# A change to a kernel

A Trainium2 kernel in Tile. Each change is traced through the code before it is run; then its result is given, and at the end why.

## The inputs

From the reference program:

~~~python
D_MODEL = 1024
BATCH = 1
SEQ = 1024
DEPTH = 1
MIX_WIDTH = D_MODEL
GDN_WIDTH = MIX_WIDTH // 2
GDN_HEAD_DIM = 64
GDN_HEADS = GDN_WIDTH // GDN_HEAD_DIM
GDN_CHUNK = 64
CONV_K = 5
SGU_WIDTH = MIX_WIDTH - GDN_WIDTH
SGU_GROUPS = 4
SGU_GROUP_DIM = SGU_WIDTH // SGU_GROUPS
SGU_CHUNK = 128
FF_DIM = 4 * D_MODEL
EPS = 1e-6
SPLIT_SIZES = (GDN_WIDTH, GDN_WIDTH, GDN_WIDTH, GDN_WIDTH,
               GDN_HEADS, GDN_HEADS, GDN_HEADS, GDN_HEADS,
               SGU_WIDTH, SGU_WIDTH)
SPLIT_POINTS = tuple(int(s) for s in np.cumsum(SPLIT_SIZES)[:-1])
IN_COLS = sum(SPLIT_SIZES)
kernel_name = "hybrid_gdn_sgu_encoder_block"
_first_inputs = setup_inputs
_narrow_inputs = setup_inputs
~~~

The reference program's inputs, by name, type and shape:

~~~text
x: float32 [1, 1024, 1024]
norm_mix: float32 [1, 1024]
w_in: float32 [1, 1024, 3104]
conv_w: float32 [1, 5, 1536]
a_log_fwd: float32 [1, 8]
dt_bias_fwd: float32 [1, 8]
a_log_bwd: float32 [1, 8]
dt_bias_bwd: float32 [1, 8]
gdn_norm: float32 [1, 64]
sgu_v_norm: float32 [1, 4, 128]
sgu_w: float32 [1, 4, 128, 128]
sgu_b: float32 [1, 4, 128]
sgu_out_norm: float32 [1, 4, 128]
w_out: float32 [1, 1024, 1024]
norm_ffn: float32 [1, 1024]
w_ff1: float32 [1, 1024, 4096]
w_ff2: float32 [1, 4096, 1024]
norm_final: float32 [1024]
~~~

## The kernel

This version passes the check below. Parts that the changes do not touch are left out, as marked.

~~~python
import math
from contextlib import ExitStack
import numpy as np
import concourse.bass as bass
import concourse.tile as tile
from concourse import mybir
from concourse._compat import with_exitstack
F32 = mybir.dt.float32
F32R = mybir.dt.float32r
I32 = mybir.dt.int32
AF = mybir.ActivationFunctionType
ALU = mybir.AluOpType
AX = mybir.AxisListType
PSUM = bass.MemoryType.PSUM
DRAM = bass.MemoryType.DRAM
P = 128
S = 1024
D = 1024
NT = D // P
NB = S // P
NH = 8
DH = 64
NPAIR = NH // 2
NF = 32
EPS = 1e-6
class Lane:
    def __init__(self, name=''):
        self.name = name
        self.q, self.cost, self.ready = [], None, 0.0
    def head(self):
        while self.q:
            gen, at = self.q[0]
            if self.cost is None:
                self.ready = max(self.ready, at)
                self.cost = next(gen, None)
            while callable(self.cost) and self.cost():
                self.cost = next(gen, None)
            if self.cost is not None:
                break
            self.q.pop(0)
        return self.cost
class Kern:
    AHEAD = 4.0
    URGENT = ("chunk0", "chunk1", "scan")
    BEHIND = ("main", "g0", "g1", "g2")
    def __init__(self, tc, ctx, a, out):
        self.tc, self.nc, self.ctx, self.a, self.out = tc, tc.nc, ctx, a, out
        self.t = dict(pe=0.0, dve=0.0, act=0.0, pool=0.0)
        self.end = 0.0
        self.after = None
        self.lanes = {k: Lane(k) for k in ("scan", "norm", "gate", "chunk0", "chunk1", "prep", "conv", "conv0", "conv1", "l0", "l1", "l2", "g0", "g1", "g2", "sgu", "sgo", "mix")}
    def side(self, lane, *gens):
        self.lanes[lane].q += [(g, self.end) for g in gens]
    def tick(self, cost, ready, chain=True):
        w, end = cost.split(), ready
        for e, c in zip(w[::2], w[1::2]):
            if e == "lat":
                end = ready = ready + float(c)
                continue
            self.t[e] = max(self.t[e], ready) + float(c)
            end = max(end, self.t[e] + 0.2)
            if chain or e == "pe":
                ready = self.t[e] + 0.2
        return end
    def step(self, lane, chain=True):
        self.end = lane.ready = self.tick(lane.cost, lane.ready, chain)
        gen = lane.q[0][0]
        with ExitStack() as st:
            if lane.name in self.URGENT:
                st.enter_context(self.tc.high_priority(offset=100))
            if self.after is not None and lane.name in self.BEHIND:
                st.enter_context(self.tc.issue_after(self.after.ins))
            lane.cost = next(gen, None)
        if lane.cost is None:
            lane.q.pop(0)
    def start(self, lane):
        e = lane.cost.split()[0]
        if e in ("pe", "lat"):
            return lane.ready
        return max(lane.ready if lane.ready > self.t[e] else 0.0, self.t[e] - self.AHEAD)
# ... lines 81 to 99 left out
    def idle(self, *lanes):
        return lambda: not any(self.lanes[k].head() for k in lanes)
    def pool(self, name, bufs=1, ctx=None, **kw):
        return (ctx or self.ctx).enter_context(self.tc.tile_pool(name=name, bufs=bufs, **kw))
    def rsqrt(self, out, in_, scale=1.0, mul=1.0):
        nc = self.nc
        nc.gpsimd.tensor_scalar(in_, in_, scale / mul ** 2, EPS / mul ** 2, ALU.mult, ALU.add)
        nc.gpsimd.tensor_tensor(out, in_, self.mhalf.broadcast_to(list(out.shape)), ALU.pow)
    def mm3(self, ps, lh, ll, rh, rl, start, stop):
        mm = self.nc.tensor.matmul
        mm(ps, lh, rh, start=start, stop=False)
        mm(ps, lh, rl, start=False, stop=False)
        mm(ps, ll, rh, start=False, stop=stop)
    def load_w(self, src, raw, w, lo):
        nc = self.nc
        nc.sync.dma_start(raw, src)
        nc.scalar.copy(w[:, 0], raw)
        lo.tensor_tensor(w[:, 1], raw, w[:, 0].bitcast(F32), ALU.subtract)
        return w
    def load_in(self, src, shape):
        raw = self.rawp.tile([P] + shape, F32, tag="raw", name="raw")
        w = self.wp.tile([P, 2] + shape, F32R, tag="w", name="w")
        return self.load_w(src, raw, w, self.nc.gpsimd)
    def consts(self):
        nc, a = self.nc, self.a
        cp = self.cp = self.pool("const")
        c = self.c = cp.tile([P, 128 + 64 * 3], F32, name="cst")
# ... lines 127 to 129 left out
        sm = cp.tile([P, 8 + 60 + 4 + 8 + 4 + 1], F32, name="smallc")
        nc.sync.dma_start(sm, a["small"])
        self.nmix = sm[:, 0:8]
        self.convw = sm[:, 8:68].rearrange("p (c t) -> p c t", t=5)
# ... lines 134 to 137 left out
        self.mhalf = cp.tile([P, 1], F32, name="mhalf")
        nc.vector.memset(self.mhalf, -0.5)
        gr = self.gr = cp.tile([P, 2, 16], F32, name="gater")
        self.alog, self.dtb = gr[:, 0], gr[:, 1]
        self.cg = cp.tile([P, 2, NPAIR, NB, 2], F32, name="cg")
        self.eg = cp.tile([P, 2, NPAIR, NB, 2], F32, name="eg")
        self.kd = cp.tile([P, 2, NPAIR, NB, 2], F32, name="kd")
        self.gl = cp.tile([P, NPAIR, NB, 2, 2], F32, name="gl")
        self.beta = cp.tile([P, 2, NPAIR, NB, 2], F32, name="beta")
        self.rstd = cp.tile([P, NB], F32, name="rstd")
    def late_consts(self):
        self.nc.sync.dma_start(self.c, self.a["cst"])
        self.nc.sync.dma_start(self.gr, self.a["gatep"].partition_broadcast(P))
    def load_x(self, dt, xp, raw):
        nc = self.nc
        h = xp.tile([P, S], F32R, name=f"xh{dt}")
        l = xp.tile([P, S], F32R, name=f"xl{dt}")
        g = self.nmix[:, dt:dt + 1]
        k = 2 if dt == 0 else 1
        for i in range(k):
            s = slice(i * S // k, (i + 1) * S // k)
            nc.sync.dma_start(raw[:, s], self.a["xT"][dt][:, s])
            nc.scalar.activation(h[:, s], raw[:, s], AF.Copy, scale=g)
            nc.vector.scalar_tensor_tensor(l[:, s], raw[:, s], g, h[:, s].bitcast(F32), ALU.mult, ALU.subtract)
        self.xh.append(h)
        self.xl.append(l)
    def tok_mm(self, ps, b, w, dts):
        tb = slice(b * P, (b + 1) * P)
        for dt in dts:
            wd = w[dt // 4]
            self.mm3(ps, self.xh[dt][:, tb], self.xl[dt][:, tb], wd[:, 0, dt % 4], wd[:, 1, dt % 4],
                     dt == 0, dt == NT - 1)
    def first(self, xp):
        nc, a, tkx, tkp = self.nc, self.a, self.tkx, self.tkp
        N = 288
        tmp = tkp.tile([P, 1024], F32, tag="V", name="tmp")
        sml = tkp.tile([P, 1024], F32, tag="VT", name="sml")
        ss = sml[:, 0:NB]
        acc = [self.psd() for _ in range(3)] + [self.psg() for _ in range(5)]
        two = [tkx.tile([P, 2, S], F32, tag=k, name="xraw") for k in ("n", "A")]
        one = lambda: self.rawp.tile([P, S], F32, tag="raw", name="xraw")
        w = []
        for dt in range(NT):
            if dt in (0, 1, 4, 7):
                k = 1 if dt in (0, 7) else 3
                pool, tag = {0: (self.wp, "w"), 1: (self.wp, "w"), 4: (tkx, "cm"), 7: (tkp, "tbd")}[dt]
                raw = self.cvp.tile([P, k, N], F32, tag="ca", name="raw", bufs=2)
                t = self.load_w(a["wz1"][:, dt:dt + k], raw, pool.tile([P, 2, k, N], F32R, tag=tag, name="w"), nc.gpsimd)
                w += [t[:, :, i] for i in range(k)]
            self.load_x(dt, xp, two[dt // 2 - 1][:, dt % 2] if 2 <= dt < 6 else one())
            if dt == 0:
                self.late_consts()
            for b in range(NB):
                tb = slice(b * P, (b + 1) * P)
                self.mm3(acc[b][:, :N], self.xh[dt][:, tb], self.xl[dt][:, tb], w[dt][:, 0], w[dt][:, 1],
                         dt == 0, dt == NT - 1)
        for b in range(NB):
            xr = (tkx, "tok") if b % 2 else (self.cvp, "cx")
            xr = xr[0].tile([P, D], F32, tag=xr[1], name="xtok", bufs=2)
            nc.sync.dma_start(xr, a["x"][b])
            nc.scalar.activation(xr, xr, AF.Square, accum_out=ss[:, b:b + 1])
        self.w0 = self.load_in(a["wqkv"][0], [NT, P])
        raw = tkp.tile([P, 3, N], F32, tag="nod", name="raw")
        for b in range(3):
            (nc.scalar.copy if b == 1 else nc.vector.tensor_copy)(raw[:, b], acc[b][:, :N])
            acc[b] = raw[:, b]
        with self.tc.high_priority(offset=400):
            self.rsqrt(self.rstd, ss, 1.0 / D)
            rst = self.psd()
            nc.tensor.transpose(rst[:NB, :P], self.rstd, self.ident)
            rsr = sml[:NB, 128:256]
            nc.vector.tensor_copy(rsr, rst[:NB, :P])
            nc.sync.dma_start(self.rs_d.rearrange("(b t) -> b t", t=P), rsr)
            nc.sync.dma_start(self.rrow, self.rs_d.partition_broadcast(P))
        gt = tmp[:, 0:256].rearrange("p (b c) -> p b c", b=NB)
        for b in range(NB):
            nc.vector.tensor_scalar(gt[:, b], acc[b][:, 256:288], self.rstd[:, b:b + 1], None, ALU.mult)
            self.evac_z(acc[b], b, 1)
        return gt, tmp, sml
    def evac_z(self, ps, b, h):
        nc = self.nc
        if b % 4 == 0:
            self.zt = self.sgup.tile([P, 4, 256], F32, tag="uv", name="zt", bufs=3)
        nc.scalar.activation(self.zt[:, b % 4], ps[:, 0:256], AF.Silu, scale=self.rstd[:, b:b + 1])
        if b % 4 == 3:
            nc.sync.dma_start(self.z_d[b - 3:b + 1, :, h * 256:h * 256 + 256].rearrange("b t c -> t b c"), self.zt)
    def project(self):
        nc = self.nc
# ... lines 226 to 230 left out
        def load(kind, p, j):
            if kind == "q":
                return self.load_in(self.a["wqkv"][p * 3 + j], [NT, P])
            return [self.load_in(self.a["ws"][p, h] if kind == "s" else self.a["wz0"][h], [4, 256]) for h in range(2)]
        def flush(n):
            while len(late) > n:
                f, *args = late.pop(0)
                f(*args)
        w = self.w0
        for it, (kind, p, j) in enumerate(items):
            nxt = None
            if kind == "q":
                n = p * 3 + j - 2
                yield lambda: n < 0 or n in self.taps
                for h in range(2):
                    yield "pe 2.6" + (" act 1 pool 2.3" if h else "")
                    if h == 0:
                        x = self.cvp.tile([P, S + 4], F32, tag="cx", name="cx", bufs=2)
                        nc.gpsimd.memset(x[:, 0:2], 0.0)
                        nc.gpsimd.memset(x[:, S + 2:S + 4], 0.0)
                    else:
                        nxt = load(*items[it + 1])
# ... lines 253 to 261 left out
            else:
                for h in range(2):
                    if kind == "s":
                        yield lambda: self.uv > 0
                    for i in range(4):
                        yield "pe 2.6 act .4" + (" act 1 pool 2.3" if h and i == 1 else "")
                        if i == 0 and kind == "s":
                            self.uv -= 1
                            uv = self.sgup.tile([P, 4, 256], F32, tag="uv", name="uv", bufs=3)
# ... lines 271 to 278 left out
    def evac_qkv(self, ps, x, h, p, j):
        self.nc.vector.tensor_tensor(x[:, 2 + h * 512:514 + h * 512], ps, self.rrow[:, h * 512:h * 512 + 512],
                                     ALU.mult)
        if h == 1:
            self.side("conv", self.conv(p, j, x))
    def evac_sgu(self, ps, uv, i, g, h):
        b = h * 4 + i
        self.nc.scalar.activation(uv[:, i], ps[:, :256], AF.Gelu, scale=self.rstd[:, b:b + 1])
        if i == 3:
            self.side("sgu", self.sgu(g, h, uv))
    def gates(self, gt, tmp, sml):
        nc = self.nc
        n = [P, NB, 16]
        sums = self.tkp.tile([P, 4, P], F32, tag="lane", name="sums")
        nc.sync.dma_start(sums, self.a["sums"])
        carve = lambda i: tmp[:, 256 + i * 128:384 + i * 128]
        e, t, s, s2 = (carve(i).rearrange("p (b c) -> p b c", b=NB) for i in range(4))
# ... lines 296 to 301 left out
        nc.scalar.activation(ea, self.alog, AF.Exp)
        nc.vector.tensor_tensor(t, gt[:, :, 16:32], self.dtb.unsqueeze(1).broadcast_to(n), ALU.add)
        nc.scalar.activation(e, t, AF.Abs)
        nc.scalar.activation(e, e, AF.Exp, scale=-1.0)
        yield "dve 5"
        nc.vector.tensor_scalar(s2, e, 2.0, None, ALU.add)
        nc.vector.reciprocal(s, s2)
        nc.vector.tensor_tensor(s, s, e, ALU.mult)
        nc.vector.tensor_tensor(s2, s, s, ALU.mult)
        nc.vector.tensor_scalar(e, s2, 1.0 / 17, 1.0 / 15, ALU.mult, ALU.add)
        nc.vector.tensor_tensor(e, e, s2, ALU.mult)
        for k in (13, 11, 9, 7, 5, 3):
            nc.vector.scalar_tensor_tensor(e, e, 1.0 / k, s2, ALU.add, ALU.mult)
        nc.vector.scalar_tensor_tensor(e, e, 1.0, s, ALU.add, ALU.mult)
        nc.vector.tensor_scalar(t, t, 0.0, None, ALU.max)
        nc.vector.scalar_tensor_tensor(t, e, 2.0, t, ALU.mult, ALU.add)
        nc.vector.scalar_tensor_tensor(t, t, -1.0, ea.unsqueeze(1).broadcast_to(n), ALU.mult, ALU.mult)
        yield "pe .6 dve .3"
        pc = self.psg()
        for r in range(2):
            g = t[:, :, r * 8:r * 8 + 8].rearrange("p b (q t) -> p q b t", t=2)
# ... lines 323 to 339 left out
        yield "pe .1 dve .4 lat 2"
        pt = self.psg()
        nc.tensor.transpose(pt[:, :P], self.cg.rearrange("p r q b t -> p (r q b t)"), self.ident)
        row = tmp[:, 768:896].rearrange("p (c i) -> p c i", c=2)
        nc.vector.tensor_copy(row, pt[:, :P].rearrange("p (c i) -> p c i", c=2))
        neg = tmp[:, 896:1024].rearrange("p (c i) -> p c i", c=2)
        nc.vector.tensor_scalar(neg[64:128], row[64:128], -1.0, None, ALU.mult)
        for c in range(2):
            for k, src in enumerate((row[0:64], neg[64:128], row[64:128])):
                nc.sync.dma_start(self.row_d[c, k], src[:, c])
        self.ncg = self.cp.tile([P, 2, NPAIR, NB, 2], F32, name="ncg")
        nc.vector.tensor_copy(self.ncg[:, 0], self.cg[:, 0])
        nc.vector.tensor_scalar(self.ncg[:, 1], self.cg[:, 1], -1.0, None, ALU.mult)
        nc.scalar.activation(v(self.eg), v(self.cg), AF.Exp)
        nc.scalar.activation(v(self.kd), v(self.kd), AF.Exp)
        self.side("prep", *(self.prep(p) for p in range(NPAIR)))
    def conv(self, p, j, x):
        nc = self.nc
        m = p * 3 + j - 2
        yield lambda: m < 0 or m in self.turned
        yield "act 1.1"
        acc = self.cvp.tile([P, S], F32, tag="ca", name="ca", bufs=2)
        cw = self.convw[:, p * 3 + j]
        nc.scalar.activation(acc, x[:, 0:S], AF.Copy, scale=cw[:, 0:1])
        for t in range(1, 5):
            yield "dve 1.2"
            nc.vector.scalar_tensor_tensor(acc, x[:, t:t + S], cw[:, t:t + 1], acc, ALU.mult, ALU.add)
        self.taps.add(p * 3 + j)
        yield "act 1.6"
        nc.scalar.activation(acc, acc, AF.Silu)
        self.side(f"conv{(p * 3 + j) % 2}", self.heads(p, j, acc))
    def heads(self, p, j, acc):
        nc, k = self.nc, p * 3 + j
        yield lambda: self.opened == k and (k < 2 or k - 2 in self.closed)
        if j < 2:
            n = self.cvp.tile([P, 2, 16], F32, tag="nrm", name="nrm", bufs=2)
        for h in range(2):
            yield "pe .5 act .5" + (" act .5 dve .6" if j < 2 else "")
            if h == 0:
                tok = self.tkx.tile([P, NB, P], F32, tag="tok", name="tok", bufs=2)
                self.opened += 1
            pt = self.psg()
            for b in range(4):
                nc.tensor.transpose(pt[:, b * P:(b + 1) * P], acc[:, (h * 4 + b) * P:(h * 4 + b + 1) * P], self.ident)
            tv = tok[:, h * 4:h * 4 + 4].rearrange("p b c -> p (b c)")
            nc.scalar.copy(tv, pt)
            if h:
                self.turned.add(p * 3 + j)
            if j < 2:
                nc.scalar.activation(pt, tv, AF.Square)
                nc.vector.tensor_reduce(n[:, 0, h * 8:h * 8 + 8], pt.rearrange("p (k d) -> p k d", d=DH), AX.X, ALU.add)
        if j < 2:
            yield "pool 3.3"
            self.rsqrt(n[:, 1], n[:, 0], mul=DH ** -0.5 if j == 0 else 1.0)
            yield "dve 1.1"
            tv = tok.rearrange("p b (t d) -> p (b t) d", d=DH)
            nc.vector.tensor_tensor(tv, tv, n[:, 1].unsqueeze(2).broadcast_to([P, 16, DH]), ALU.mult)
        nc.sync.dma_start(self.tok_d[p, j], tok.rearrange("p b c -> p (b c)"))
        for h in range(2 if j < 2 else 0):
            if h == 0:
                yield lambda: self.gram == p
            yield "pe .5 act .5"
            if self.cmp != p:
                self.cmp, self.cm = p, self.tkx.tile([P, 2, S], F32, tag="cm", name="cm")
            pt = self.psg()
            for b in range(4):
                nc.tensor.transpose(pt[:, b * P:(b + 1) * P], tok[:, h * 4 + b], self.ident)
            nc.scalar.copy(self.cm[:, j, h * 512:h * 512 + 512], pt)
        self.closed.add(k)
        self.ready[p] += 1
        if self.ready[p] == 3:
            self.side(f"chunk{p % 2}", self.stage1(p, self.cm))
    def prep(self, p):
        nc, tkp = self.nc, self.tkx
        b16 = lambda x: x.rearrange("p b t -> p (b t)").unsqueeze(2).broadcast_to([P, 16, 64])
        rows = slice(p * 16, p * 16 + 16)
        def load(v, k):
            for c in range(2):
                nc.sync.dma_start(v[c * 64:c * 64 + 64].rearrange("p u i -> p (u i)"),
                                  self.row_d[c, k, rows].rearrange("k i -> (k i)").partition_broadcast(64))
        def decay(v, part, m):
            yield "pool 1.9"
            nc.gpsimd.tensor_tensor(v, v, b16(part), ALU.subtract)
            yield "act 2.8"
            nc.scalar.activation(v, v, AF.Abs)
            nc.scalar.activation(v, v, AF.Exp, scale=-1.0)
            yield "pool 2.3"
            nc.gpsimd.tensor_tensor(v, v, self.mask_a[:, m].unsqueeze(1).broadcast_to([P, 16, 64]), ALU.mult)
        yield lambda: self.gram >= p
        yield "lat 4"
        A = tkp.tile([P, 32, 64], F32, tag="A", name="A")
# ... lines 431 to 434 left out
        n = tkp.tile([P, 32, 64], F32, tag="n", name="n")
# ... lines 436 to 440 left out
    def stage1(self, p, cm):
        nc, tkp = self.nc, self.tkp
        U = 32
# ... lines 444 to 448 left out
        for hh in range(2):
            yield "pe 2.6 dve 2.4"
            for w in (0, 1):
                ps = self.psg()
                for b in range(NB):
                    for c in range(2):
# ... lines 455 to 462 left out
        self.gram += 1
        nc.sync.dma_start(self.a_d[p], A.rearrange("p u i -> p (u i)"))
        yield lambda: self.merged == p
        X = tkp.tile([P, 32, 32], F32, tag="lane", name="lane")
# ... lines 467 to 472 left out
        nod = tkp.tile([P, U, 32], F32, tag="nod", name="nod")
# ... lines 474 to 476 left out
        bl = tkp.tile([P, 32], F32, tag="bl", name="bl")
        bu = tkp.tile([P, 2, 16], F32, tag="bu", name="bu")
# ... lines 479 to 481 left out
        for k in range(30, 0, -1):
            m = 31 - k
            yield f"dve {.12 + m * k / 480:.2f}"
            t = tkp.tile([P, 240], F32, tag="lt", name="lt")
            tv = t[:, :m * k].rearrange("p (c r) -> p c r", r=k)
            nc.vector.tensor_tensor(tv, X[:, k:k + 1, 0:k].broadcast_to([P, m, k]),
                                    X[:, k + 1:32, k:k + 1].broadcast_to([P, m, k]), ALU.mult)
            nc.vector.tensor_tensor(X[:, k + 1:32, 0:k], X[:, k + 1:32, 0:k], tv, ALU.add)
        yield lambda: p == 0 or p - 1 in self.solved
        yield "dve 2.6"
        nc.vector.memset(X.rearrange("p c r -> p (c r)")[:, 0:1024:33], 1.0)
        nc.vector.tensor_tensor(X, X, bl.unsqueeze(2).broadcast_to([P, 32, 32]), ALU.mult)
        V = tkp.tile([P, U, 32], F32, tag="V", name="V")
        VT = tkp.tile([P, U, 32], F32, tag="VT", name="VT")
# ... lines 496 to 498 left out
        yt = tkp.tile([P, U, 32], F32, tag="lane", name="yt")
        for g in range(2):
            yield "pe 1.2 act 1"
            py = self.psg()
            for u in range(16):
                for q in (0, 2):
# ... lines 505 to 511 left out
        T = self.tbd
        ph = self.psg()
        for q in (1, 3):
            qs = slice(q * 32, q * 32 + 32)
            q0 = slice(q * 32 - 32, q * 32)
            for u in range(16):
                nc.tensor.matmul(ph[q0, u * 32:u * 32 + 32], yt[qs, u], V[qs, u], start=True, stop=True)
                nc.tensor.matmul(ph[qs, u * 32:u * 32 + 32], V[qs, 16 + u], yt[qs, 16 + u], start=True, stop=True)
            for s_, r, o in ((q0, 0, 32), (qs, 1, 0)):
                nc.scalar.mul(T[s_, r * 16:r * 16 + 16, o:o + 32], ph[s_].rearrange("p (u j) -> p u j", j=32), -1.0)
        self.merged += 1
        for q in range(4):
            yield "dve .35 act .5"
            qs = slice(q * 32, q * 32 + 32)
            o = 32 * (q % 2)
            nc.vector.tensor_copy(T[qs, 0:16, o:o + 32], V[qs, 0:16])
            nc.scalar.copy(T[qs, 16:32, o:o + 32], VT[qs, 16:32])
        nc.sync.dma_start(self.t_d[p], T.rearrange("p u i -> p (u i)"))
        self.solved.add(p)
    def sgu_init(self):
        nc, sp = self.nc, self.sgup
        self.sgv = sp.tile([P, 512], F32, name="sgv")
        nc.sync.dma_start(self.sgv, self.a["sgug"].partition_broadcast(P))
        raw = self.rawp.tile([P, 4, P], F32, tag="raw", name="raw")
        self.sgw = self.load_w(self.a["sguw"], raw, sp.tile([P, 2, 4, P], F32R, name="sgw"), nc.gpsimd)
    def sgu(self, g, h, uv):
        nc, sp = self.nc, self.sgup
        gv, ws = self.sgv, self.sgw
        u, v = uv[:, :, 0:P], uv[:, :, P:2 * P]
        n4 = [P, 4, P]
        def scaled(x):
            yield "act .5 dve .6"
            sq = self.psg().rearrange("p (b c) -> p b c", c=P)
            nc.scalar.activation(sq, x, AF.Square)
            n = sp.tile([P, 2, 4], F32, tag="sn", name="sn", bufs=2)
            nc.vector.tensor_reduce(n[:, 0], sq, AX.X, ALU.add)
            yield "pool 1.2"
            self.rsqrt(n[:, 1], n[:, 0], 1.0 / P)
            yield "act .65"
            for b in range(4):
                nc.scalar.activation(x[:, b], x[:, b], AF.Copy, scale=n[:, 1, b:b + 1])
        def last(m):
            yield from scaled(m)
            nc.sync.dma_start(self.sg_d[h * 4:h * 4 + 4, :, g].rearrange("b t c -> t b c"), m)
        yield from scaled(v)
        yield "act .5 pool 1.2"
        vs = sp.tile([P, 2, 4, P], F32R, tag="vs", name="vs")
        nc.scalar.copy(vs[:, 0], v)
        nc.gpsimd.tensor_tensor(vs[:, 1], v, vs[:, 0].bitcast(F32), ALU.subtract)
        yield "pe .7 dve .6"
        pm = self.psg()
        self.mm3(pm, ws[:, 0, g], ws[:, 1, g], vs[:, 0].rearrange("p b c -> p (b c)"),
                 vs[:, 1].rearrange("p b c -> p (b c)"), True, True)
        m = sp.tile(n4, F32, tag="sm", name="sm", bufs=2)
        pmv = pm.rearrange("p (b c) -> p b c", c=P)
        nc.vector.tensor_tensor(m, pmv, gv[:, g * P:g * P + P].unsqueeze(1).broadcast_to(n4), ALU.mult)
        yield "dve .7"
        nc.vector.scalar_tensor_tensor(m, m, self.sgub[:, g:g + 1], u, ALU.add, ALU.mult)
        self.uv += 1
        self.side("sgo", last(m))
    def groups(self, p):
        for i, b in enumerate((0, 7, 1, 6, 2, 5, 3, 4)):
            self.side(f"l{(p * NB + i) % 3}", self.load_group(p, b, p * NB + i))
    def state(self, p):
        if p not in self.st:
            sp = self.scanp
            self.st[p] = dict(MT=sp.tile([P, NB, 2, P], F32, tag="MT", name="MT"),
                              Pst=sp.tile([P, NB, 2, 2, DH], F32, tag="Pst", name="Pst"),
                              QT=sp.tile([P, NB, 2, P], F32, tag="QT", name="QT"),
                              oacc=sp.tile([P, NB, P], F32, tag="oacc", name="oacc"), done=set())
        return self.st[p]
    def load_group(self, p, b, k):
        nc, gp = self.nc, self.groupp
# ... lines 585 to 590 left out
        qk = gp.tile([P, 2, 2, DH], F32, tag="qk", name="qk", bufs=3)
        vke = gp.tile([P, 2, 3, DH], F32, tag="vke", name="vke", bufs=3)
        tv = self.tok_d[p].rearrange("j p (b c) -> p j b c", c=P)
        nc.sync.dma_start(qk.rearrange("p j t d -> p j (t d)"), tv[:, 0:2, b])
        nc.sync.dma_start(vke[:, :, 0], tv[:, 2, b].rearrange("p (t d) -> p t d", d=DH))
        for src, dst in ((self.t_d, Tr), (self.a_d, Ar)):
            td = src[p].rearrange("p (r b t i) -> p r b t i", r=2, b=NB, t=2)
            for c in range(2):
                h = slice(c * 64, c * 64 + 64)
                nc.sync.dma_start(dst[h, :, :, c * 64:c * 64 + 64], td[h, :, b])
        yield "pool 2.4"
        qe = gp.tile([P, 2, 2, DH], F32, tag="qe", name="qe", bufs=4)
        n4 = [P, 2, 2, DH]
        e = self.eg[:, :, p, b].rearrange("p r t -> p t r").unsqueeze(3).broadcast_to(n4)
        nc.gpsimd.tensor_tensor(vke[:, :, 1:3], qk[:, 1].unsqueeze(2).broadcast_to(n4), e, ALU.mult)
        nc.gpsimd.tensor_tensor(qe, qk[:, 0].unsqueeze(2).broadcast_to(n4), e, ALU.mult)
        m4 = [64, 2, 2, DH]
        for c in range(2):
            h = slice(c * 64, c * 64 + 64)
            nc.gpsimd.tensor_tensor(Kr[h, :, :, c * 64:c * 64 + 64], qk[h, 1].unsqueeze(1).broadcast_to(m4),
                                    self.kd[h, :, p, b].unsqueeze(3).broadcast_to(m4), ALU.mult)
        mt = st["MT"][:, b].rearrange("p t (c d) -> p (t c) d", c=2)
        nc.gpsimd.tensor_tensor(mt, self.i64.unsqueeze(1).broadcast_to([P, 4, 64]),
                                self.gl[:, p, b].rearrange("p t c -> p (t c)").unsqueeze(2).broadcast_to([P, 4, 64]),
                                ALU.mult)
        self.side(f"g{k % 3}", self.group(p, b, k, st, Tr, Ar, Kr, vke, qe))
    def group(self, p, b, k, st, Tr, Ar, Kr, vke, qe):
        nc, gp = self.nc, self.groupp
        yield "pe .87 act .5"
        uw = gp.tile([P, 2, 2, P], F32, tag="uw", name="uw", bufs=3)
        pu = self.psg()
        for r in range(2):
            for t in range(2):
# ... lines 624 to 626 left out
        yield "pe 1.8 act 1.1 dve .5"
        pa, pp = self.psg(), self.psg()
        for l, ps in ((Kr, pp), (Ar, pa)):
            for r in range(2):
                for t in range(2):
                    nc.tensor.matmul(ps[:, (r * 2 + t) * P:(r * 2 + t + 1) * P], l[:, r, t], uw[:, r, t],
                                     start=True, stop=True)
        self.used.add(k)
        kw = gp.tile([P, 2, 2, DH], F32, tag="kw", name="kw", bufs=3)
        pv = pp.rearrange("p (r t k d) -> p k t r d", r=2, t=2, k=2)
# ... lines 637 to 641 left out
        nc.vector.tensor_tensor(qe, qe, av[:, 1], ALU.subtract)
        oa = st["oacc"][:, b].rearrange("p (t d) -> p t d", d=DH)
        nc.scalar.copy(oa, av[:, 0, :, 0])
        nc.vector.tensor_tensor(oa, oa, av[:, 0, :, 1], ALU.add)
        yield "pe .45 dve .4 act .3"
        pt = self.psg()
        for t in range(2):
            nc.tensor.transpose(pt[:, t * P:(t + 1) * P], kw[:, t].rearrange("p r d -> p (r d)"), self.ident)
            nc.tensor.transpose(pt[:, 256 + t * P:384 + t * P], qe[:, t].rearrange("p r d -> p (r d)"), self.ident)
        mt = st["MT"][:, b].rearrange("p t i -> p (t i)")
        nc.vector.tensor_tensor(mt, mt, pt[:, 0:256], ALU.subtract)
        nc.scalar.copy(st["QT"][:, b].rearrange("p t i -> p (t i)"), pt[:, 256:512])
        st["done"].add(b)
        self.left.add(k)
    def scan(self, p):
        nc = self.nc
        NC = 2 * NB
        ready = lambda b: lambda: p in self.st and {b, NB - 1 - b} <= self.st[p]["done"]
        yield ready(0)
        yield "dve .4"
        sp, st = self.scanp, self.st[p]
        s = sp.tile([P, NC, 2, DH], F32, tag="S", name="S", bufs=1)
        st["S"] = s
        F, B = slice(0, 64), slice(64, 128)
        ch = lambda x, h, k: x[h, k // 2, k % 2]
        mt = lambda h, k, t: st["MT"][h, k // 2, t, (k % 2) * 64:(k % 2) * 64 + 64]
        nc.gpsimd.memset(s[F, 0], 0.0)
        nc.gpsimd.memset(s[B, NC - 1], 0.0)
        nc.vector.tensor_copy(s[F, 1], ch(st["Pst"], F, 0))
        nc.vector.tensor_copy(s[B, NC - 2], ch(st["Pst"], B, NC - 1))
        for k in range(1, NC - 1):
# ... lines 673 to 679 left out
            pv = pm[:, 0:128].rearrange("p (t d) -> p t d", t=2)
            nc.vector.tensor_tensor(s[F, k + 1], pv[F], ch(st["Pst"], F, k), ALU.add)
            nc.vector.tensor_tensor(s[B, j - 1], pv[B], ch(st["Pst"], B, j), ALU.add)
        oa = st["oacc"]
        for g in range(2):
            yield "pe 1.4 dve .6"
            po = self.psg()
            for i in range(4):
                b = g * 4 + i
# ... lines 689 to 693 left out
            ov = oa[:, g * 4:g * 4 + 4].rearrange("p b c -> p (b c)")
            nc.vector.tensor_tensor(ov, ov, po, ALU.add)
        self.side("norm", self.norm(p, oa))
    def norm(self, p, oa):
        nc, sp = self.nc, self.scanp
        yield "act .5 dve .6"
        z = sp.tile([P, NB, P], F32, tag="zp", name="zp", bufs=1)
        nc.sync.dma_start(z, self.z_d[:, :, p * P:(p + 1) * P].rearrange("b t c -> t b c"))
        n = sp.tile([P, 2, 16], F32, tag="on", name="on", bufs=1)
        for g in range(2):
            if g:
                yield "act .5 dve .6"
            sq = self.psg()
            nc.scalar.activation(sq, oa[:, g * 4:g * 4 + 4].rearrange("p b c -> p (b c)"), AF.Square)
            nc.vector.tensor_reduce(n[:, 0, g * 8:g * 8 + 8], sq.rearrange("p (k d) -> p k d", d=DH), AX.X, ALU.add)
        yield "pool 3.3"
        self.rsqrt(n[:, 1], n[:, 0], 1.0 / DH)
        yield "dve 2.2"
        ok = oa.rearrange("p b (t d) -> p (b t) d", d=DH)
        nc.vector.tensor_tensor(ok, ok, n[:, 1].unsqueeze(2).broadcast_to([P, 16, DH]), ALU.mult)
        nc.vector.tensor_tensor(oa, oa, z, ALU.mult)
        yield from self.to_cm(oa, self.gdng, "A", p)
        self.normed.add(p)
    def to_cm(self, t, gain, *key):
        nc = self.nc
        yield lambda: self.mixes
        for h in range(2):
            yield "pe .5 act .5 dve .7"
            if h == 0:
                k = self.mixes.pop(0)
                m = self.mix[key] = self.mixp.tile([P, 2, S], F32R, tag=f"mix{k}", name="mix")
                self.slot[key] = k
            pt = self.psg()
            hs = slice(h * 512, h * 512 + 512)
            for i in range(4):
                nc.tensor.transpose(pt[:, i * P:i * P + P], t[:, h * 4 + i], self.ident)
            nc.scalar.activation(m[:, 0, hs], pt, AF.Copy, scale=gain)
            nc.vector.scalar_tensor_tensor(m[:, 1, hs], pt, gain, m[:, 0, hs].bitcast(F32), ALU.mult, ALU.subtract)
        self.done.add(key)
    def mix_b(self, g, after=()):
        yield lambda: all(k in self.mix for k in after)
        yield lambda: self.mixes
        yield "lat 4"
        t = self.mixp.tile([P, NB, P], F32, tag="tmp", name="sgt")
        self.nc.sync.dma_start(t, self.sg_d[:, :, g].rearrange("b t c -> t b c"))
        yield from self.to_cm(t, self.ogain[:, g:g + 1], "B", g)
    def outproj(self, *rounds):
# ... lines 741 to 743 left out
        t = [tkx.tile([P, 2, D], F32, tag=k, name="x1") for k in ("cm", "n", "A")]
        self.x1 = [t[b // 2][:, b % 2] for b in range(6)] + [tkx.tile([P, D], F32, tag="tok", name="x1", bufs=2) for _ in range(2)]
        for b in range(NB):
            nc.sync.dma_start(self.x1[b], self.a["x"][b])
        raw = tkp.tile([P, 4, 512], F32, tag="tbd", name="raw")
        count = [0]
        def load(keys, h):
            ws = []
            for k, i in keys:
                c = count[0] % 4
                count[0] += 1
                w = tkp.tile([P, 2, 512], F32R, tag=("V", "VT", "lane", "nod")[c], name="wo")
                src = self.a["wo"][i + (4 if k == "B" else 0)][:, h * 512:h * 512 + 512]
                ws.append(self.load_w(src, raw[:, c], w, nc.vector))
            return ws
        todo = [(keys, h) for keys in rounds for h in range(2)]
        w = load(*todo[0])
        for it, (keys, h) in enumerate(todo):
# ... lines 762 to 764 left out
            for b in range(NB):
# ... lines 766 to 770 left out
                for i in range(len(keys)):
                    self.mm3(ps, mix[i][:, 0, tb], mix[i][:, 1, tb], w[i][:, 0], w[i][:, 1],
                             i == 0, i == len(keys) - 1)
                nc.vector.tensor_tensor(self.x1[b][:, hs], ps, self.x1[b][:, hs], ALU.add)
            w = nxt
            if h:
                self.mixes += [self.slot[k] for k in keys]
    def phase3(self):
        nc, a, x1 = self.nc, self.a, self.x1
        with ExitStack() as ctx:
            xp = self.pool("xf", 1, ctx, reuse_waits="tile")
            wp = self.pool("wf", 1, ctx, reuse_waits="tile")
            ps = self.pool("ps3", 1, ctx, space=PSUM)
            ps1 = lambda: ps.tile([P, 512], F32, tag="f1", name="psf1", bufs=4)
            ps2 = lambda: ps.tile([P, 512], F32, tag="f2", name="psf2", bufs=4)
            ss = xp.tile([P, 2, NB], F32, name="ss2")
            r4 = xp.tile([P, NB], F32, name="r4")
            scr = lambda: wp.tile([P, D], F32, tag="scr", name="scr", bufs=1)
            for h in range(2):
                bs = slice(h * 4, h * 4 + 4)
                for b in range(h * 4, h * 4 + 4):
                    nc.scalar.activation(scr(), x1[b], AF.Square, accum_out=ss[:, 0, b:b + 1])
                self.rsqrt(ss[:, 1, bs], ss[:, 0, bs], 1.0 / D)
                nc.vector.tensor_tensor(r4[:, bs], ss[:, 1, bs], ss[:, 1, bs], ALU.mult)
            xh = [xp.tile([P, S], F32R, name=f"fh{dt}") for dt in range(NT)]
            xl = [xp.tile([P, S], F32R, name=f"fl{dt}") for dt in range(NT)]
            for h in range(2):
                hs = slice(h * 512, h * 512 + 512)
                for dt in range(NT):
                    pt = ps1()
                    for i in range(4):
                        nc.tensor.transpose(pt[:, i * P:i * P + P], x1[h * 4 + i][:, dt * P:(dt + 1) * P], self.ident)
                    g = self.nffn[:, dt:dt + 1]
                    nc.scalar.activation(xh[dt][:, hs], pt, AF.Copy, scale=g)
                    nc.vector.scalar_tensor_tensor(xl[dt][:, hs], pt, g, xh[dt][:, hs].bitcast(F32), ALU.mult,
                                                   ALU.subtract)
            CH = 4
            for c in range(NF // CH):
                ff = []
                for i in range(CH):
                    ft = c * CH + i
                    w = self.load_w(a["w1"][ft].rearrange("p t f -> p (t f)"), wp.tile([P, D], F32, tag="raw", name="raw", bufs=2),
                                    wp.tile([P, 2, D], F32R, tag="w1", name="w1", bufs=2), nc.vector)
                    f = wp.tile([P, 2, S], F32R, tag="ff", name="ff", bufs=5)
                    for h in range(2):
                        hs = slice(h * 512, h * 512 + 512)
                        pf = ps1()
                        for dt in range(NT):
                            ds = slice(dt * P, (dt + 1) * P)
                            self.mm3(pf, w[:, 0, ds], w[:, 1, ds], xh[dt][:, hs], xl[dt][:, hs], dt == 0, dt == NT - 1)
                        r = wp.tile([P, 512], F32, tag="relu", name="relu", bufs=2)
                        nc.scalar.activation(r, pf, AF.Relu)
                        nc.vector.tensor_tensor(r, r, r, ALU.mult)
                        nc.scalar.copy(f[:, 0, hs], r)
                        nc.vector.tensor_tensor(f[:, 1, hs], r, f[:, 0, hs].bitcast(F32), ALU.subtract)
                    ff.append(f)
                for n in range(2):
                    ns = slice(n * 512, n * 512 + 512)
                    w2 = [self.load_w(a["w2"][c * CH + i][:, ns], wp.tile([P, 512], F32, tag="raw", name="raw", bufs=2),
                                      wp.tile([P, 2, 512], F32R, tag="w2", name="w2", bufs=5), nc.vector)
                          for i in range(CH)]
                    for b in range(NB):
                        tb = slice(b * P, (b + 1) * P)
                        pf = ps2()
                        for i in range(CH):
                            self.mm3(pf, ff[i][:, 0, tb], ff[i][:, 1, tb], w2[i][:, 0], w2[i][:, 1], i == 0, i == CH - 1)
                        nc.vector.scalar_tensor_tensor(x1[b][:, ns], pf, r4[:, b:b + 1], x1[b][:, ns], ALU.mult,
                                                       ALU.add)
            nf = wp.tile([P, D], F32, tag="nf", name="nf", bufs=1)
            nc.sync.dma_start(nf, a["nfin"].partition_broadcast(P))
            fs = xp.tile([P, 2, NB], F32, name="fs")
            for b in range(NB):
                nc.scalar.activation(scr(), x1[b], AF.Square, accum_out=fs[:, 0, b:b + 1])
                self.rsqrt(fs[:, 1, b:b + 1], fs[:, 0, b:b + 1], 1.0 / D)
                nc.vector.scalar_tensor_tensor(x1[b], x1[b], fs[:, 1, b:b + 1], nf, ALU.mult, ALU.mult)
                nc.sync.dma_start(self.out[b], x1[b])
    def scratch(self):
        dp = self.pool("scratch", 1, space=DRAM)
        self.z_d = dp.tile([NB, P, 512], F32, name="z_d")
        self.rs_d = dp.tile([S], F32, name="rs_d")
        self.row_d = dp.tile([2, 3, 64, 64], F32, name="row_d")
        self.tok_d = dp.tile([NPAIR, 3, P, NB * P], F32, name="tok_d")
        self.a_d = dp.tile([NPAIR, P, 32 * 64], F32, name="a_d")
        self.t_d = dp.tile([NPAIR, P, 32 * 64], F32, name="t_d")
        self.sg_d = dp.tile([NB, P, 4, P], F32, name="sg_d")
    def build(self):
        nc, a = self.nc, self.a
        self.scratch()
        self.consts()
        pctx, left, side, conv, right = (ExitStack() for _ in range(5))
        ps = self.pool("ps", 1, pctx, space=PSUM)
        ring = ["d", "d", "s"]
        def psd():
            ring.append(ring.pop(0))
            return ps.tile([P, 512], F32, tag=ring[-1], name="psd", bufs=2 if ring[-1] == "d" else 1)
        self.psd = psd
        self.psg = lambda: ps.tile([P, 512], F32, tag="g", name="psg", bufs=5)
        self.pss = lambda: ps.tile([P, 512], F32, tag="s", name="pss", bufs=1)
        L, R = dict(reuse_waits="tile"), dict(side="right", reuse_waits="tile")
        xp = self.pool("xg", 1, right, **R)
        self.rrow = self.pool("rowp", 1, right, **R).tile([P, S], F32, name="rrow")
        self.rawp = self.pool("rawp", 2, right, **R)
        self.wp = self.pool("wp", 3, right, **R)
        self.tkx = self.pool("tkx", 1, **L)
        self.tkp = self.pool("tkp", 1, left, **L)
        self.sgup = self.pool("sgup", 1, side, **L)
        self.cvp = self.pool("cvp", 1, conv, **L)
        self.xh, self.xl = [], []
        self.merged, self.gram, self.nfree, self.nA, self.solved, self.turned, self.opened, self.closed, self.cmp, self.ready = 0, 0, 0, {}, set(), set(), 0, set(), -1, [0] * NPAIR
        self.side("gate", self.gates(*self.first(xp)))
        self.sgu_init()
        self.tbd = self.tkp.tile([P, 32, 64], F32, tag="tbd", name="tbd")
        nc.gpsimd.memset(self.tbd, 0.0)
        self.t.update(dve=2.0, act=4.0, pool=3.0)
        self.run(self.project())
# ... lines 886 to 893 left out
        self.ring, self.gi, self.used, self.left = [], 0, set(), set()
        for nm, k in (("Tr", 3), ("Ar", 3), ("Kr", 3)):
            self.ring.append([gp.tile([P, 2, 2, P], F32, name=f"{nm}{i}", bufs=1) for i in range(k)])
# ... lines 897 to 907 left out
        A = lambda *p: [("A", i) for i in p]
        B = lambda *g: [("B", i) for i in g]
        self.run(self.outproj(B(0, 1), A(0, 1), B(2, 3), A(2, 3)))
        self.after = None
        right.close()
        left.close()
# ... lines 914 to 916 left out
def block_kernel(ctx, tc, a, out):
    Kern(tc, ctx, a, out).build()
def constants():
    i = np.arange(P)
    same = (i[:, None] // 64) == (i[None, :] // 64)
    f = np.float32
    j, k = i[:, None] % 64, np.arange(64)[None, :]
    pre = (same & (i[:, None] <= i[None, :])).astype(f)
    suf = (same & (i[:, None] >= i[None, :])).astype(f)
    h0 = np.repeat((i[:, None] < 64).astype(f), P, 1)
    return np.ascontiguousarray(np.concatenate([
        np.eye(P, dtype=f), (j <= k).astype(f), (j >= k).astype(f), (j == k).astype(f)], 1)), \
        np.ascontiguousarray(np.stack([pre, suf, h0, 1 - h0], 1))
def layouts(i):
    A = {k: np.asarray(v) for k, v in i.items()}
# ... lines 932 to 947 left out
    r["small"] = c(np.concatenate([
        A["norm_mix"][0].reshape(NT, P).T, cw, A["sgu_b"][0].T, A["norm_ffn"][0].reshape(NT, P).T, og,
        np.tile(A["gdn_norm"][0], 2)[:, None]], 1))
# ... lines 951 to 954 left out
    r["wo"] = c(A["w_out"][0].reshape(NT, P, D))
    r["w1"] = c(A["w_ff1"][0].reshape(NT, P, NF, P).transpose(2, 1, 0, 3))
    r["w2"] = c(A["w_ff2"][0].reshape(NF, P, D))
    r["nfin"] = c(A["norm_final"])
    return r
def kernel(**inputs):
    import concourse.bacc as bacc
# ... lines 962 to 964 left out
    for name, v in layouts(inputs).items():
        arrays[f"in_{name}"] = v
        a[name] = nc.dram_tensor(f"in_{name}", v.shape, F32, kind="ExternalInput").ap()
    out = nc.dram_tensor("out", (NB, P, D), F32, kind="ExternalOutput").ap()
    with tile.TileContext(nc, schedule_with_timeline_sim=True) as tc:
        block_kernel(tc, a, out)
    r = run_bass_kernel_spmd(nc, [arrays], core_ids=[0])
    return r.results[0]["out"].reshape(1, S, D)
~~~

## The check

Each version is built for the chip and then run in the instruction-level simulator with its race detector on. The run must end, and the outputs must be finite and agree with the reference within bounds. A version can fail by a data race, a semaphore race, a deadlock, NaN or inf, wrong values, a read of memory that it has not written, or a refusal by the build. The simulator fills memory that was never written with NaN and refuses most reads of bytes that still belong to an earlier tile. Tile gives a tile its slot at its first write; tiles of one tag take their slots in the order in which the code first writes them, while other ready work may be reordered; a deadlock over slots is found when the kernel is built. The race detector takes semaphore waits and drains, with what follows from them, as order. Queue order serves between TensorE's matmuls and transposes, except in the row-tile case below; on another engine it does not order a compute instruction's write after an earlier compute instruction's read, whatever the distance. It also counts as data races, when nothing orders them, two engines on one PSUM bank and 32-partition quadrant, reads included; two matmuls from different row tiles of one tiling mode into one bank and quadrant; and two Pool instructions in which different Q7 cores both read or both write the same 16 partitions, the cores being counted from each operand's start partition. A wait on an engine's compute instruction covers its earlier compute instructions. Most reads of SBUF or PSUM bytes last written under another tensor's name are refused, padding included.

## Change 1, to the kernel above

~~~diff
--- before.py
+++ after.py
@@ -386,8 +386,9 @@
             if h:
                 self.turned.add(p * 3 + j)
             if j < 2:
-                nc.scalar.activation(pt, tv, AF.Square)
-                nc.vector.tensor_reduce(n[:, 0, h * 8:h * 8 + 8], pt.rearrange("p (k d) -> p k d", d=DH), AX.X, ALU.add)
+                sq = self.cvp.tile([P, 512], F32, tag="sq", name="sq", bufs=2)
+                nc.scalar.activation(sq, tv, AF.Square)
+                nc.vector.tensor_reduce(n[:, 0, h * 8:h * 8 + 8], sq.rearrange("p (k d) -> p k d", d=DH), AX.X, ALU.add)
         if j < 2:
             yield "pool 3.3"
             self.rsqrt(n[:, 1], n[:, 0], mul=DH ** -0.5 if j == 0 else 1.0)
~~~

### Trace

1. The diff has one hunk, in `heads`, for j < 2. A new tile `sq` ([P, 512] F32, tag "sq", bufs=2, pool `cvp`) takes the Square output that went into `pt`, a PSUM bank of tag "g". The `tensor_reduce` then reads `sq` instead of `pt`. No semaphore or index changes. `cvp` gains 2 × 512 × 4 = 4096 bytes per partition.

2. Operands. `tv` is `tok[:, h*4:h*4+4]` flattened, 4 × 128 = 512 columns, the same as `sq`. ScalarE may write fp32 to SBUF. VectorE reads `sq` as 8 × 64 and writes 8 columns of `n[:, 0, h*8:h*8+8]`. Shapes and engines are legal, and the single SBUF input raises no quadrant question.

3. Is `sq` written under its own name before it is read? `nc.scalar.activation(sq, tv, AF.Square)` covers all 512 columns, and the reduce follows. Tile tracks that read-after-write between ScalarE and VectorE, so the bytes are defined.

4. Does the slot rotation of "sq" tangle? Trip k=0 h=0 takes slot 0, h=1 slot 1, and k=1 h=0 takes slot 0 again after the first reduce. A middle trip (k=6) and the last q/k trip (p=3, j=1) behave alike. Each tile has one writer and one reader, emitted together with no yield between, so no tile is held while another lane is awaited.

5. What does `pt` lose? It is now released after `nc.scalar.copy(tv, pt)`. The Square-over-copy write and the VectorE read of that bank vanish, along with their waits. The next user of the bank still waits for the copy, so the bank has no unordered pair.

6. Is there room in SBUF? While `project` runs, the const pool, `xg`, `rowp`, `rawp`, `wp`, `tkx`, `tkp`, `sgup` and `cvp` are all open. `right.close()` and `left.close()` come only after `project`, and `cvp` is in use by the convolutions. The bytes per partition need adding, each tile padded to 32 bytes.

7. Const: c 320 × 4 = 1280, smallc 85 × 4 = 340 → 352, mhalf 32, gater 128, six of 512 (cg, eg, kd, gl, beta, ncg) = 3072, rstd 32. Sum 4896.

8. Right side: `xg` holds xh and xl, 16 × 4096 = 65536. `rrow` is 4096. "raw" is 2 × 4096 = 8192. "w" is 3 × (2 × 8 × 128 × 4 = 8192) = 24576. Sum 102400.

9. `tkx`: n, A and cm at 8192 each, tok 2 × 4096. Sum 32768. `tkp`: V, VT, lane and nod at 4096 each, tbd 8192, bl 128, bu 128, lt 960. Sum 25792.

10. `sgup`: uv 3 × 4096 = 12288, sgv 2048, sgw 4096, vs 4096, sm 2 × 2048 = 4096, sn 2 × 32 = 64. Sum 26688. `cvp` before: ca 2 × 4096 = 8192, cx 2 × 4128 = 8256 (1028 × 4 = 4112, padded), nrm 2 × 128 = 256. Sum 16704.

11. Total before: 4896 + 102400 + 32768 + 25792 + 26688 + 16704 = 209248. The Trainium skill's SBUF page gives 224 KiB active less 16 KiB of DMA-descriptor scratch, about 208 KiB, or 212992 bytes. The old kernel leaves 3744 bytes and fits.

12. After the change: 209248 + 4096 = 213344, which is 352 bytes over 212992. Could padding account for the excess? Without it, smallc loses 12, mhalf 28 and the two cx slots 32 in all, giving 213272, still 280 over.

13. Could another pool lend the space? "sq" is a new tag, so it shares no slot with ca, cx or nrm, and its first use comes in `heads` during `project`, with xh and xl still feeding `tok_mm`. Nothing printed closes a pool before then. Parts of consts, stage1, prep and build are left out; unseen tiles in these pools could only add bytes.

14. Weighing: dataflow, slot order and bank use come out clean. The space sum does not: the printed tiles alone exceed the usable partition by a few hundred bytes, met when the pools are placed, before any run. The margin is thin and the limit is stated as approximate, which leaves some doubt. The forecast is that the build refuses the kernel for lack of SBUF space.

Verdict before the run: the build refuses it (chance of passing: 10 in 100).

### Result

The version was refused by the build.

~~~text
ValueError: Not enough space for pool "cvp" with 20.3125 kb per partition, max_allocated=0 in MemoryType.SB. There was 19.8125 kb per partition left
  Pool allocated at kernel.py:103
  line 971, in kernel: block_kernel(tc, a, out)
~~~

## Trying a fix

Steps 11 and 12 found this: `sq` with `bufs=2` takes "cvp" from 16704 to 20800 bytes, the message's 20.3125 kb, against 19.8125 kb, or 20288 bytes, left. The repair must free 512 bytes; one `sq` slot frees 2048 and keeps the squares in SBUF.

~~~diff
--- before.py
+++ after.py
@@ -387,5 +387,5 @@
                 self.turned.add(p * 3 + j)
             if j < 2:
-                sq = self.cvp.tile([P, 512], F32, tag="sq", name="sq", bufs=2)
+                sq = self.cvp.tile([P, 512], F32, tag="sq", name="sq", bufs=1)
                 nc.scalar.activation(sq, tv, AF.Square)
                 nc.vector.tensor_reduce(n[:, 0, h * 8:h * 8 + 8], sq.rearrange("p (k d) -> p k d", d=DH), AX.X, ALU.add)
~~~

The pool now needs 16704 + 2048 = 18752 bytes, or 18.3125 kb, so 1.5 kb stays free. With one slot, each Square waits for the preceding `tensor_reduce`, an instruction earlier in program order that awaits only earlier work, so no cycle over slots arises. No yield separates writer from reader. The remaining risk is that the size refusal hid a fault in the changed schedule or in left-out lines. Chance of passing: 91 in 100.

The patched version passed the check.

The run confirms that the build accepts the smaller pool and that the checked schedule has no deadlock or race; it was not run on a chip. The patch cures the fault and keeps the squares in SBUF. It gives up the second buffer, and with it the overlap of a Square with the reduce before it. "each Square waits for the preceding `tensor_reduce`" is false for the first Square into `sq`, which has none before it.

## Why change 1 failed

The rule behind the message: a pool must fit in the partition space that the pools open beside it leave, and without `offset=` each tag counts with its slot size times `bufs`. Before the change the squares lay in `pt`, a PSUM bank already held for the transposes, so they took nothing from SBUF, and `cvp` fitted with 3584 bytes to spare.

On a chip. The build refuses this version, so no program exists and nothing reaches a chip.

The trace in hindsight. The forecast was right. Step 10's `cvp` sum and the 4096 bytes of step 1 decided it: together they equal the size that the message gives for the pool. Step 12's "352 bytes over 212992" is false: the true excess is 512 bytes. Its "still 280 over" falls with it. Step 11's "leaves 3744 bytes" is false for the same reason: 20288 − 16704 = 3584. Both figures are off by the same 160 bytes, which the message does not itemise; the sums rested on pools partly left out, as step 13 says. The result settles the doubt about the approximate limit: the shortage is real.

To carry over. When a change moves scratch from a PSUM bank to a new tag in an SBUF pool, multiply its bytes by `bufs` and add all pools open at that time against the usable partition size.
